# A change to a kernel

A Trainium2 kernel in raw Bass. Each change is traced through the code before it is run; then its result is given, and at the end why.

## The inputs

From the reference program:

~~~python
D_MODEL = 1024
BATCH = 1
SEQ = 256
DEPTH = 1
N_MIXERS = 2
D_RNN = 1280
LRU_BLOCKS = 16
LRU_BLOCK_W = D_RNN // LRU_BLOCKS
CONV_W = 4
LRU_C = 8.0
N_HEADS = 16
N_KV_HEADS = 4
HEAD_DIM = 64
GROUP = N_HEADS // N_KV_HEADS
WINDOW = 128
ATT_BLOCK = WINDOW
Q_DIM = N_HEADS * HEAD_DIM
KV_DIM = N_KV_HEADS * HEAD_DIM
QKV_DIM = Q_DIM + 2 * KV_DIM
N_GROUPS = 4
EXPERTS_PER_GROUP = 8
N_EXPERTS = N_GROUPS * EXPERTS_PER_GROUP
TOP_K = 2
D_EXPERT = 512
MOE_BLOCK = 128
ALPHA = (2 * DEPTH) ** 0.25
BETA = (8 * DEPTH) ** -0.25
LN_EPS = 1e-5
N_REC_LAYERS = (DEPTH + N_MIXERS - 1) // N_MIXERS
N_ATT_LAYERS = DEPTH // N_MIXERS
DEPTH_2 = 2
ALPHA_2 = (2 * DEPTH_2) ** 0.25
BETA_2 = (8 * DEPTH_2) ** -0.25
N_A = (DEPTH_2 + 1) // 2
N_B = DEPTH_2 // 2
D_FF = 2816
ML_HEADS = 4
ML_DQK = D_MODEL // (2 * ML_HEADS)
ML_DV = D_MODEL // ML_HEADS
ML_QK = ML_HEADS * ML_DQK
ML_PROJ = 2 * ML_QK + 2 * D_MODEL + 4 * ML_HEADS
CHUNK = 64
N_Q_HEADS = D_MODEL // HEAD_DIM
BLOCK = 128
def setup_inputs(seed=0):
    out = dict(first_inputs(seed))
    for name, value in second_inputs(seed + 1).items():
        if name != "x":
            out[name + "_2"] = value
    return out
def setup_inputs(seed=0):
    import zlib
    import numpy as np
    out = dict(_drawn_inputs(seed))
    spreads = {}
    factors = {'rec_conv_b': 2.821,
     'rec_b_r': 34.006,
     'rec_b_i': 26.102,
     'moe_b_group': 4.853,
     'moe_b_expert': 4.93,
     'ml_norm_g_2': 26.488,
     'at_sink_2': 31.648}
    for name, (base, spread) in spreads.items():
        noise = np.random.default_rng([zlib.crc32(name.encode()), seed]).standard_normal(out[name].shape)
        drawn = base * np.exp(spread * noise) if base else spread * noise
        out[name] = __import__('jax').numpy.asarray(drawn.astype(out[name].dtype))
    for name, factor in factors.items():
        out[name] = (out[name] * factor).astype(out[name].dtype)
    return out
~~~

## The kernel

This version passes the check below. Parts that the changes do not touch are left out, as marked.

~~~python
from contextlib import ExitStack
import numpy as np
import concourse.bass as bass
from concourse import mybir
F32 = mybir.dt.float32
F32R = mybir.dt.float32r
I32 = mybir.dt.int32
ALU = mybir.AluOpType
ACT = mybir.ActivationFunctionType
AX_X = mybir.AxisListType.X
P = 128
T = 256
TT = T // P
D = 1024
KT = D // P
HALF = 512
D_RNN, BW, CONV = 1280, 80, 4
CH = D_RNN // P
GROUPS = CH // 2
PERIOD = int(np.lcm(BW, P)) // P
def gate_tiles():
    tiles, col = [], 0
    for c in range(PERIOD):
        lo, hi, row = c * P, c * P + P, [(c, 0, P)]
# ... lines 25 to 30 left out
        for a, first, rows in row:
# ... lines 32 to 34 left out
GATE_TILES, GATE_COLS = gate_tiles()
ALPHA = 2.0 ** 0.25
EPS = 1e-5
NG, EPG, NE = 4, 8, 32
C = 64
SLOTS = 2 * T
BLOCKS = T // C
ALPHA_2 = 4.0 ** 0.25
FF, FSTEP = 2816, 256
NSTEP = FF // FSTEP
MLH, DQK, DV = 4, 128, 256
NH, HD, NKV = 16, 64, 4
WINDOW = 128
NEG = -1e30
UNIT = 2048
RING = 12
N_LN = 8
WARM = (0, 8)
SPLIT_NORMS = (1, 3, 4, 6)
NORM_AFTER = (2, 4, 5, 7)
class Own:
    def __init__(self, eng, sem):
        self.eng, self.sem, self.n = eng, sem, 0
    def did(self, ins):
        ins.then_inc(self.sem, 1)
        self.n += 1
        return self.n
    def then(self, ins):
        self.eng.wait_ge(self.sem, self.did(ins))
def build(nc, A, out):
    ctx = ExitStack()
    with ctx:
        def sb(name, shape, dt=F32):
            return ctx.enter_context(nc.sbuf_tensor(name, shape, dt))
        def sem(name):
            return ctx.enter_context(nc.semaphore(name))
        ring = sb("ring", [P, RING, UNIT])
        arena_at = nc.sbuf_base
        arena = sb("arena", [P, 6 * UNIT])
        split = [[nc.alloc_sbuf_tensor_at(f"split_{kind}_{part}", [P, UNIT], F32R,
                                          offset=arena_at + (2 * j + i) * UNIT * 4)
                  for i, part in enumerate(("hi", "lo"))] for j, kind in enumerate("gud")]
        x_tok = sb("x_tok", [P, TT, D])
        xT = sb("xT", [P, KT, T])
        parts_at = nc.sbuf_base
        x_parts = sb("x_parts", [P, 2 * KT * T])
        x_hi, x_lo = [nc.alloc_sbuf_tensor_at(f"x_{part}", [P, KT, T], F32R, offset=parts_at + i * KT * T * 4)
                      for i, part in enumerate(("hi", "lo"))]
        h_hi = sb("h_hi", [P, 2, 2, T], F32R)
        h_lo = sb("h_lo", [P, 2, 2, T], F32R)
        work = sb("work", [P, 4 * T])
        silu = work[:, 0:2 * T].rearrange("p (a t) -> p a t", a=2)
        h_raw = work[:, 2 * T:].rearrange("p (a t) -> p a t", a=2)
        gb_row = sb("gb_row", [P, 2, D])
        ident = sb("ident", [P, P])
        upper = sb("upper", [P, P])
        lower = sb("lower", [P, P])
        strict = sb("strict", [P, P])
# ... lines 93 to 102 left out
        bank = [ctx.enter_context(nc.psum_tensor(f"bank{i}", [P, HALF], F32)) for i in range(8)]
# ... lines 104 to 112 left out
        UR = 3 * GROUPS
        UA = 2 * RING
        UM = 6 * NE
        def unit_view(n, k):
            return unit(n).rearrange("p (k n) -> p k n", k=k)
        recA_used = sem("recA_used")
        block = ctx.enter_context(nc.Block())
        G = {}
# ... lines 121 to 123 left out
                                          "t", "y", "const", "q")}
        buf = lambda a: [arena[:, a + g * 512:a + g * 512 + 512].rearrange("p (b t) -> p b t", b=2)
                         for g in range(2)]
        xp = [arena[:, g * 518:g * 518 + 518].rearrange("p (b t) -> p b t", b=2) for g in range(2)]
        xc = arena[:, 1040:1040 + CH * T].rearrange("p (n t) -> p n t", n=CH)
        th_r, th_i, root, rec_b, h_b = buf(3600), buf(4624), buf(5648), buf(6672), buf(7696)
        gelu = arena[:, 8720:8720 + CH * T].rearrange("p (n t) -> p n t", n=CH)
        lam_q = sb("lam_q", [P, 12, CH])
        mo = {n: sem("moe_" + n) for n in (
            "logit", "e1", "e2", "exp1", "exp2", "assign", "rank", "pos", "gath", "gath_ev", "start", "xe",
            "ha", "hb", "silu", "h", "tr", "hT", "y", "ysb", "h0", "diag", "rows", "rows_sb", "sel", "comb")}
        xs = arena[:, 0:KT * 768].rearrange("p (k s) -> p k s", k=KT)
        onehot = arena[:, 6144:7168].rearrange("p (t s) -> p t s", t=TT)
        xe = [arena[:, 7168 + i * 512:7680 + i * 512].rearrange("p (k c) -> p k c", k=KT) for i in range(2)]
        sil_e, h_e = arena[:, 8192:8704], arena[:, 8704:9216]
        hT_e = [arena[:, 9216 + i * 256:9472 + i * 256].rearrange("p (k c) -> p k c", k=4) for i in range(2)]
        y_e = [arena[:, 9728 + i * 512:10240 + i * 512] for i in range(2)]
        rows_b = arena[:, 10752:11776].rearrange("p (v t) -> p v t", v=4)
        rows_diag = arena[:, 8192:9216].rearrange("p (v t j) -> p v t j", v=4, t=TT)
        pick_e = [arena[:, 11776 + i * 256:12032 + i * 256] for i in range(2)]
        route_w = sb("route_w", [P, KT, NG + NE])
        route_b = sb("route_b", [P, NG + NE])
        RT = work
        iota_s = sb("iota_s", [P, SLOTS])
# ... lines 148 to 150 left out
        def rt(a, *shape):
            n = int(np.prod(shape))
            v = RT[:, a:a + n]
            if len(shape) == 2:
                return v.rearrange("p (a b) -> p a b", b=shape[1])
            if len(shape) == 3:
                return v.rearrange("p (a b c) -> p a b c", b=shape[1], c=shape[2])
            return v
# ... lines 159 to 171 left out
        v_pos = [rt(680, TT), rt(682, TT)]
# ... lines 173 to 180 left out
        def sync_program(sp):
            sp.dma_start(x_tok[:], A["x"][0].rearrange("(t p) d -> p t d", p=P)).then_inc(s_x, 16)
            for n in range(UR):
                if n == GROUPS:
# ... lines 185 to 213 left out
            def first_free(slot):
                if slot >= UR - RING:
                    sp.wait_ge(recA_used, slot + 1)
                    sp.sem_inc(landed[slot], 16)
                elif slot < UR - RING - 1:
                    sp.wait_ge(recA_used, RING + slot + 1)
                else:
                    sp.wait_ge(G["ln_in"], 2 * TT)
# ... lines 222 to 225 left out
                    def free(j, p=p):
                        if j < 4:
                            sp.wait_ge(mo["ha"] if j < 2 else mo["hb"], 2 * it + p - 1)
                        else:
                            sp.wait_ge(mo["y"], 2 * it + p - 1)
# ... lines 231 to 237 left out
            for t in range(TT):
                for hf in range(2):
                    h = slice(hf * HALF, (hf + 1) * HALF)
                    sp.wait_ge(G["ln_half"], 4 * (N_LN - 1) + 2 * t + hf + 1)
                    sp.dma_start(rows[t][:, h], x_tok[:, t, h]).then_inc(s_out, 16)
            sp.wait_ge(s_out, 64)
        in2 = [A["ffn_w_in_2"][l, i].rearrange("(k p) n -> p k n", p=P) for l in range(2) for i in range(2)]
# ... lines 245 to 259 left out
        FIRST = UA + UM
# ... lines 261 to 275 left out
        def add_columns(name, w, c, used, n):
            for j in range(2):
                at_unit[name, n + j] = FIRST + len(units)
                units.append((4, w[:, 4 * j:4 * j + 4, c * 512:(c + 1) * 512], used))
            return n + 2
        def add_rows(name, w, n, L):
            for j in range(4):
                at_unit[name, n + j] = FIRST + len(units)
                units.append((2, w[:, 2 * j:2 * j + 2, :], (G["ln_in"], 4 * L + 4)))
# ... lines 285 to 296 left out
        def unit_used(n):
            if n < FIRST:
                e, j = (n - UA) // 6, (n - UA) % 6
                return (mo["ha"] if j < 2 else mo["hb"] if j < 4 else mo["y"]), e + 1
            return units[n - FIRST][2]
        def later_loads(sp):
            for n in range(FIRST, FIRST + len(units)):
                k, src, _ = units[n - FIRST]
                sp.wait_ge(*unit_used(n - RING))
                sp.dma_start(unit_view(n, k), src).then_inc(landed[n % RING], 16)
        def here(eng, n):
            eng.wait_ge(landed[n % RING], 16 * (n // RING + 1))
        ov = {n: sem("ov_" + n) for n in ("load", "xe", "h", "silu", "hm", "tr", "hT", "y", "ysb", "sel", "comb")}
        def each_overflow(eng):
            with eng.Fori(1, BLOCKS) as b:
                with eng.Fori(0, NE) as e:
                    yield (b - 1) * NE + e, b, e
        def overflow_loads(sp):
            sp.wait_ge(mo["y"], NE)
            for n, b, e in each_overflow(sp):
                sp.wait_ge(ov["y"], n + 1)
                for j in range(6):
                    w = (w1, w3)[j % 2] if j < 4 else w2
                    k0, kn = (4 * (j // 2), 4) if j < 4 else (2 * (j - 4), 2)
                    src = w[bass.ds(e, 1), :, k0:k0 + kn, :].rearrange("e p k f -> (e p) k f")
                    sp.dma_start(unit_view(j, kn), src).then_inc(ov["load"], 16)
# ... lines 323 to 366 left out
        def norm_pool(pool, L):
            g_src, b_src, s = (A["ln_g"], A["ln_b"], L) if L < 2 else (A["ln_g_2"], A["ln_b_2"], L - 2)
            gs = g_src.rearrange("l s d -> (l s) d")[s:s + 1, :]
            bs = b_src.rearrange("l s d -> (l s) d")[s:s + 1, :]
            if L > 0:
                pool.wait_ge(G["ln_half"], 4 * L)
            pool.dma_start(gb_row[:, 0, :], gs.broadcast_to((P, D))).then_inc(s_gbrow, 16)
            pool.dma_start(gb_row[:, 1, :], bs.broadcast_to((P, D))).then_inc(s_gbrow, 16)
            for t in range(TT):
                pool.wait_ge(G["ln_var"], 2 * L + t + 1)
                nc.gpsimd.tensor_tensor(rstd[:, t:t + 1], var_eps[:, t:t + 1], neg_half[:, 0:1], ALU.pow) \
                    .then_inc(G["ln_rstd"], 1)
        def norm_dve(dve, own, L, alpha):
            def residual(t, hf):
                dve.wait_ge(G["ln_in"], 4 * L + 2 * t + hf + 1)
                v = x_tok[:, t, hf * HALF:(hf + 1) * HALF]
                own.then(nc.vector.scalar_tensor_tensor(out=v, in0=v, scalar=alpha, in1=bank[2 * t + hf][:],
                                                        op0=ALU.mult, op1=ALU.add))
                own.did(nc.vector.bn_stats(stats[:, t, hf, :], v))
            def moments(t):
                dve.wait_ge(own_dve, own.n)
                own.then(nc.vector.bn_aggr(mean_var[:, t, :], stats[:, t, :, :].rearrange("p a b -> p (a b)")))
                nc.vector.tensor_scalar(var_eps[:, t:t + 1], mean_var[:, t, 1:2], EPS, None, ALU.add).then_inc(G["ln_var"], 1)
            def centred(t, hf):
                h = slice(hf * HALF, (hf + 1) * HALF)
                own.did(nc.vector.scalar_tensor_tensor(out=x_tok[:, t, h], in0=x_tok[:, t, h], scalar=mean_var[:, t, 0:1],
                                                       in1=gb_row[:, 0, h], op0=ALU.subtract, op1=ALU.mult))
            def scaled(t, hf):
                h = slice(hf * HALF, (hf + 1) * HALF)
                dve.wait_ge(own_dve, own.n)
                dve.wait_ge(G["ln_rstd"], 2 * L + t + 1)
                nc.vector.scalar_tensor_tensor(out=x_tok[:, t, h], in0=x_tok[:, t, h], scalar=rstd[:, t:t + 1],
                                               in1=gb_row[:, 1, h], op0=ALU.mult, op1=ALU.add).then_inc(G["ln_half"], 1)
            if L > 0:
                dve.wait_ge(G["ln_half"], 4 * L)
            residual(0, 0)
            residual(0, 1)
# ... lines 404 to 419 left out
                    nc.vector.tensor_tensor(x_lo[:, 4 * b:4 * b + 4, t * P:(t + 1) * P], turned(t, b),
                                            x_hi[:, 4 * b:4 * b + 4, t * P:(t + 1) * P].bitcast(F32), ALU.subtract) \
                        .then_inc(G["ln_lo"], 1)
        def turned(t, b):
            return bank[4 + 2 * t + b][:].rearrange("p (k j) -> p k j", k=4)
        def norm_evac_act(act, L):
            to = x_hi if L in SPLIT_NORMS else xT
            for t in range(TT):
                for b in range(2):
                    act.wait_ge(G["ln_tr"], 4 * L + 2 * t + b + 1)
                    nc.scalar.activation(to[:, 4 * b:4 * b + 4, t * P:(t + 1) * P], turned(t, b), ACT.Copy).then_inc(G["ln_evac"], 1)
        def keep_warm(pe, n):
            for i in range(n):
                nc.tensor.matmul(bank[7][:, 0:P], ident[:], ident[:], start=True, stop=True)
        def norm_pe(pe, L):
            for t in range(TT):
                keep_warm(pe, WARM[t])
                for k in range(KT):
                    if k % 4 == 0:
                        pe.wait_ge(G["ln_half"], 4 * L + 2 * t + k // 4 + 1)
                    i = nc.tensor.transpose(bank[4 + 2 * t + k // 4][:, (k % 4) * P:(k % 4 + 1) * P],
                                            x_tok[:, t, k * P:(k + 1) * P], ident[:])
                    if k % 4 == 3:
                        i.then_inc(G["ln_tr"], 1)
        def xT_ready(pe, L):
            pe.wait_ge(G["ln_evac"], 4 * (L + 1))
# ... lines 446 to 457 left out
        GATE_PIECES = 2 * len(pieces)
        def columns(n, o):
            for b in range(2):
                for k in range(KT):
                    i = nc.tensor.matmul(o[:, b * T:(b + 1) * T], unit_view(n, KT)[:, k, b * P:(b + 1) * P],
                                         xT[:, k, :], start=(k == 0), stop=(k == KT - 1))
            i.then_inc(recA_used, 1)
# ... lines 465 to 530 left out
        def rec_act(act):
            for b in (0, 2):
                act.wait_ge(s_xT0, b + 1)
                nc.scalar.activation(xT[:, 2 * b:2 * b + 2, :], bank[b][:].rearrange("p (a t) -> p a t", a=2), ACT.Copy).then_inc(s_xT0b, 1)
            for g in range(GROUPS):
                act.wait_ge(recA_used, g + 1)
# ... lines 537 to 540 left out
            for g in range(GROUPS + 2):
                if g < GROUPS:
# ... lines 543 to 547 left out
                    nc.scalar.activation(xp[g % 2][:, :, CONV - 1:], bank[(GROUPS + g) % 2][:].rearrange("p (b t) -> p b t", b=2),
                                         ACT.Copy).then_inc(r["x_sb"], 1)
                if g >= 2:
                    q = g - 2
# ... lines 552 to 636 left out
        def moe_pe(pe):
# ... lines 638 to 640 left out
            for t in range(TT):
                for k in range(KT):
                    i = nc.tensor.matmul(lgp[:, t, :], xT[:, k, t * P:(t + 1) * P], route_w[:, k, :],
                                         start=(k == 0), stop=(k == KT - 1))
            i.then_inc(mo["logit"], 1)
            pe.wait_ge(mo["assign"], 1)
            rk = bank[1][:, 0:64].rearrange("p (t n) -> p t n", t=TT)
            nc.tensor.matmul(rk[:, 0, :], strict[:], A12[:, 0, :], start=True, stop=True)
            nc.tensor.matmul(rk[:, 1, :], strict[:], A12[:, 1, :], start=True, stop=False)
            nc.tensor.matmul(rk[:, 1, :], ones[:], A12[:, 0, :], start=False, stop=True)
            nc.tensor.matmul(bank[2][:, 0:NE], ones[:], A12[:, 0, :], start=True, stop=False)
            nc.tensor.matmul(bank[2][:, 0:NE], ones[:], A12[:, 1, :], start=False, stop=True).then_inc(mo["rank"], 1)
            pe.wait_ge(mo["pos"], 1)
            for k in range(KT):
                for t in range(TT):
                    i = nc.tensor.matmul(bank[k][:], x_tok[:, t, k::KT], onehot[:, t, :],
                                         start=(t == 0), stop=(t == TT - 1))
                i.then_inc(mo["gath"], 1)
            pe.wait_ge(mo["gath_ev"], KT)
            pe.wait_ge(mo["diag"], 1)
            for j in range(2):
                i = nc.tensor.matmul(bank[j][:], ones[:], rows_diag[:, 2 * j:2 * j + 2].rearrange("p v t j -> p (v t j)"),
                                     start=True, stop=True)
            i.then_inc(mo["rows"], 1)
            pe.wait_ge(mo["rows_sb"], 2)
            pe.wait_ge(mo["h0"], 1)
            def hidden(e, p, count):
                pe.wait_ge(mo["xe"], e + 1)
                for k in range(KT):
                    for j in range(2):
                        n = 6 * p + 2 * (k // 4) + j
                        if k % 4 == 0:
                            pe.wait_ge(landed[n], count)
                        i = nc.tensor.matmul(bank[4 + p][64 * j:64 * j + 64, :], xe[p][:, k, :], unit_view(n, 4)[:, k % 4, :],
                                             start=(k == 0), stop=(k == KT - 1))
                    if k % 4 == 3:
                        i.then_inc(mo["ha"] if k < 4 else mo["hb"], 1)
            def down(e, p, count):
                pe.wait_ge(mo["hT"], e + 1)
                for k in range(4):
                    n = 6 * p + 4 + k // 2
                    if k % 2 == 0:
                        pe.wait_ge(landed[n], count)
                    for j in range(2):
                        i = nc.tensor.matmul(bank[6][64 * j:64 * j + 64, :], hT_e[p][:, k, :],
                                             unit_view(n, 2)[:, k % 2, j * HALF:(j + 1) * HALF], start=(k == 0), stop=(k == 3))
                i.then_inc(mo["y"], 1)
            def turn(e, p):
                pe.wait_ge(mo["h"], e + 1)
                for k in range(4):
                    i = nc.tensor.transpose(bank[7][:, k * P:(k + 1) * P], h_e[:, k::4], ident[:])
                i.then_inc(mo["tr"], 1)
            def combine(e, p, first=False, last=False):
                pe.wait_ge(mo["ysb"], e + 1)
                pe.wait_ge(mo["sel"], e + 1)
                for t in range(TT):
                    for j in range(2):
                        i = nc.tensor.matmul(bank[2 * t + j][:], pick_e[p][64 * j:64 * j + 64, t * P:(t + 1) * P],
                                             y_e[p][64 * j:64 * j + 64, :], start=first, stop=last, skip_group_check=True)
                        if last:
                            i.then_inc(G["ln_in"], 1)
                if not last:
                    i.then_inc(mo["comb"], 1)
# ... lines 704 to 720 left out
            with pe.If(over > C):
# ... lines 722 to 724 left out
                for n, b, e in each_overflow(pe):
                    pe.wait_ge(ov["xe"], n + 1)
                    pe.wait_ge(ov["load"], 96 * (n + 1))
                    for k in range(KT):
# ... lines 729 to 744 left out
                    pe.wait_ge(ov["sel"], n + 1)
                    for t in range(TT):
                        for j in range(2):
                            i = nc.tensor.matmul(bank[2 * t + j][:], pick_e[0][64 * j:64 * j + 64, t * P:(t + 1) * P],
                                                 y_e[0][64 * j:64 * j + 64, :], start=False, stop=False, skip_group_check=True)
                    i.then_inc(ov["comb"], 1)
            combine(NE - 1, 1, last=True)
        def moe_dve(dve, own):
            th = own.then
            dve.wait_ge(mo["logit"], 1)
            lgp = bank[0][:, 0:128].rearrange("p (t n) -> p t n", t=TT)[:, :, 0:NG + NE]
            for t in range(TT):
                own.did(nc.vector.tensor_tensor(lg[:, t, :], lgp[:, t, :], route_b[:], ALU.add))
            dve.wait_ge(own_dve, own.n)
            gl = lg[:, :, 0:NG]
            el = [lg[:, t, NG:].rearrange("p (g i) -> p g i", g=NG) for t in range(TT)]
            th(nc.vector.tensor_reduce(v_gmax, gl, AX_X, ALU.max))
            for t in range(TT):
                i = nc.vector.tensor_scalar(g_e[:, t, :], gl[:, t, :], v_gmax[:, t:t + 1], None, ALU.subtract)
            i.then_inc(mo["e1"], 1)
            def first_max(dst, values, vmax, n):
                for t in range(TT):
                    own.did(nc.vector.scalar_tensor_tensor(out=dst[:, t, :], in0=values[:, t, :], scalar=vmax[:, t:t + 1],
                                                           in1=i_8m[:, 0:n], op0=ALU.is_ge, op1=ALU.mult))
                dve.wait_ge(own_dve, own.n)
                th(nc.vector.tensor_reduce(v_m, dst, AX_X, ALU.min))
                for t in range(TT):
                    own.did(nc.vector.tensor_scalar(dst[:, t, :], dst[:, t, :], v_m[:, t:t + 1], None, ALU.is_equal))
                dve.wait_ge(own_dve, own.n)
# ... lines 774 to 784 left out
            first_max(oh[1], e_c, v_v2, EPG)
            nc.vector.tensor_tensor(v_ed, v_v2, v_v1, ALU.subtract).then_inc(mo["e2"], 1)
            for kk in range(2):
                for t in range(TT):
# ... lines 789 to 792 left out
            a12 = A12.rearrange("p t n -> p (t n)")
            nc.vector.tensor_tensor(a12, flat(A1[0]), flat(A1[1]), ALU.add).then_inc(mo["assign"], 1)
            dve.wait_ge(mo["exp1"], 1)
            th(nc.vector.tensor_reduce(v_gsum, g_e, AX_X, ALU.add))
            th(nc.vector.reciprocal(v_ggate, v_gsum))
            dve.wait_ge(mo["exp2"], 1)
            th(nc.vector.tensor_scalar(v_p1, v_ed, 1.0, None, ALU.add))
            th(nc.vector.reciprocal(v_p1, v_p1))
            th(nc.vector.tensor_tensor(gates[0], v_p1, v_ggate, ALU.mult))
            th(nc.vector.tensor_tensor(gates[1], v_ed, gates[0], ALU.mult))
            dve.wait_ge(mo["rank"], 1)
            rk = v_rank
            own.did(nc.vector.tensor_copy(rk, bank[1][:, 0:64].rearrange("p (t n) -> p t n", t=TT)))
# ... lines 806 to 810 left out
            nc.vector.tensor_copy(start_i[0:1, NE:NE + 1], cmax[0:1, :]).then_inc(mo["start"], 1)
            for t in range(TT):
                own.did(nc.vector.tensor_tensor(v_q[:, t, :], rk[:, t, :], v_start, ALU.add))
            dve.wait_ge(own_dve, own.n)
            for kk in range(2):
                th(nc.vector.tensor_tensor(v_t, v_q, A1[kk].rearrange("p t g i -> p t (g i)"), ALU.mult))
                th(nc.vector.tensor_reduce(v_pos[kk], v_t, AX_X, ALU.add))
            for t in range(TT):
                th(nc.vector.tensor_scalar(onehot[:, t, :], iota_s[:], v_pos[0][:, t:t + 1], None, ALU.is_equal))
                i = nc.vector.scalar_tensor_tensor(out=onehot[:, t, :], in0=iota_s[:], scalar=v_pos[1][:, t:t + 1],
                                                   in1=onehot[:, t, :], op0=ALU.is_equal, op1=ALU.add)
            i.then_inc(mo["pos"], 1)
            own.did(nc.vector.memset(xs[:, :, SLOTS:], 0.0))
            for k in range(1, KT, 2):
                dve.wait_ge(mo["gath"], k + 1)
                nc.vector.tensor_copy(xs[:, k, 0:SLOTS], bank[k][:]).then_inc(mo["gath_ev"], 1)
            for v, val in enumerate((v_pos[0], v_pos[1], gates[0], gates[1])):
                i = nc.vector.tensor_tensor(rows_diag[:, v], ident[:].unsqueeze(1).broadcast_to((P, TT, P)),
                                            val.unsqueeze(2).broadcast_to((P, TT, P)), ALU.mult)
            i.then_inc(mo["diag"], 1)
            for b in range(BLOCKS):
                own.did(nc.vector.tensor_scalar(place[:, b, :], v_start, slot_p, float(C * b), ALU.add, ALU.add))
                own.did(nc.vector.tensor_scalar(v_full, v_cnt, float(-C * b), slot_p, ALU.add, ALU.is_gt))
                dve.wait_ge(own_dve, own.n)
                th(nc.vector.scalar_tensor_tensor(out=place[:, b, :], in0=place[:, b, :], scalar=1.0, in1=v_full,
                                                  op0=ALU.add, op1=ALU.mult))
                th(nc.vector.tensor_scalar(place[:, b, :], place[:, b, :], -1.0, None, ALU.add))
            dve.wait_ge(mo["rows"], 1)
            for j in range(2):
                nc.vector.tensor_copy(rows_b[:, 2 * j:2 * j + 2, :], bank[j][:].rearrange("p (v t) -> p v t", v=2)) \
                    .then_inc(mo["rows_sb"], 1)
            nc.vector.memset(h_e[0:64, :], 0.0).then_inc(mo["h0"], 1)
            dve.wait_ge(mo["rows_sb"], 2)
            def select(e, p):
                at_e = place[:, 0, e:e + 1] if isinstance(e, int) else place[:, 0, bass.ds(e, 1)]
                nc.vector.scalar_tensor_tensor(out=pick_e[p], in0=rows_b[:, 0, :], scalar=at_e, in1=rows_b[:, 2, :],
                                               op0=ALU.is_equal, op1=ALU.mult).then_inc(own_sel, 1)
                nc.vector.scalar_tensor_tensor(out=sel_tmp, in0=rows_b[:, 1, :], scalar=at_e, in1=rows_b[:, 3, :],
                                               op0=ALU.is_equal, op1=ALU.mult).then_inc(own_sel, 1)
            def select_sum(p, s):
                nc.vector.tensor_tensor(pick_e[p], pick_e[p], sel_tmp, ALU.add).then_inc(s, 1)
            def expert(e, p, first=False):
                if not first:
                    dve.wait_ge(mo["comb"], e - 1)
                select(e, p)
                dve.wait_ge(own_sel, 2 * e + 2)
                select_sum(p, mo["sel"])
                dve.wait_ge(mo["silu"], e + 1)
                nc.vector.tensor_tensor(h_e[64:128, :], sil_e[64:128, :], bank[4 + p][64:128, :], ALU.mult).then_inc(mo["h"], 1)
                dve.wait_ge(mo["tr"], e + 1)
                nc.vector.tensor_copy(hT_e[p], bank[7][:].rearrange("p (k c) -> p k c", k=4)[:, :, C:]).then_inc(mo["hT"], 1)
# ... lines 862 to 867 left out
            with dve.If(over > C):
                dve.wait_ge(mo["comb"], NE - 1)
                for n, b, e in each_overflow(dve):
                    dve.wait_ge(ov["comb"], n + 1)
                    at_b = place.rearrange("p b e -> p (b e)")[:, bass.ds(n + NE, 1)]
                    nc.vector.scalar_tensor_tensor(out=pick_e[0], in0=rows_b[:, 0, :], scalar=at_b, in1=rows_b[:, 2, :],
                                                   op0=ALU.is_equal, op1=ALU.mult).then_inc(own_sel, 1)
                    nc.vector.scalar_tensor_tensor(out=sel_tmp, in0=rows_b[:, 1, :], scalar=at_b, in1=rows_b[:, 3, :],
                                                   op0=ALU.is_equal, op1=ALU.mult).then_inc(own_sel, 1)
                    dve.wait_ge(own_sel, 2 * NE + 2 * n + 2)
                    select_sum(0, ov["sel"])
                    dve.wait_ge(ov["silu"], n + 1)
                    nc.vector.tensor_tensor(h_e[64:128, :], sil_e[64:128, :], bank[4][64:128, :], ALU.mult).then_inc(ov["hm"], 1)
                    dve.wait_ge(ov["tr"], n + 1)
                    nc.vector.tensor_copy(hT_e[0], bank[7][:].rearrange("p (k c) -> p k c", k=4)[:, :, C:]).then_inc(ov["hT"], 1)
            ffn_first_dve(dve, 0)
        def moe_act(act):
            act.wait_ge(mo["e1"], 1)
            nc.scalar.activation(g_e, g_e, ACT.Exp).then_inc(mo["exp1"], 1)
            act.wait_ge(mo["e2"], 1)
            nc.scalar.activation(v_ed, v_ed, ACT.Exp).then_inc(mo["exp2"], 1)
            for k in range(0, KT, 2):
                act.wait_ge(mo["gath"], k + 1)
                nc.scalar.activation(xs[:, k, 0:SLOTS], bank[k][:], ACT.Copy).then_inc(mo["gath_ev"], 1)
            def gate(e, p):
                act.wait_ge(mo["hb"], e + 1)
                nc.scalar.activation(sil_e[64:128, :], bank[4 + p][0:64, :], ACT.Silu).then_inc(mo["silu"], 1)
            def keep(e, p, first=False):
                act.wait_ge(mo["y"], e + 1)
                if not first:
                    act.wait_ge(mo["comb"], e - 1)
                nc.scalar.activation(y_e[p], bank[6][:], ACT.Copy).then_inc(mo["ysb"], 1)
            gate(0, 0)
            gate(1, 1)
# ... lines 902 to 912 left out
            with act.If(over > C):
                act.wait_ge(mo["comb"], NE - 1)
                for n, b, e in each_overflow(act):
                    act.wait_ge(ov["h"], n + 2)
                    nc.scalar.activation(sil_e[64:128, :], bank[4][0:64, :], ACT.Silu).then_inc(ov["silu"], 1)
                    act.wait_ge(ov["y"], n + 2)
                    act.wait_ge(ov["comb"], n + 1)
                    nc.scalar.activation(y_e[0], bank[6][:], ACT.Copy).then_inc(ov["ysb"], 1)
        def moe_pool(pool, own):
            pool.wait_ge(mo["start"], 1)
            pool.wait_ge(mo["gath_ev"], KT)
            def pick(e, p):
                at = pool.value_load(start_i[0:1, bass.ds(e, 1)] if not isinstance(e, int) else start_i[0:1, e:e + 1],
                                     min_val=0, max_val=SLOTS)
                nc.gpsimd.tensor_copy(xe[p], xs[:, :, bass.ds(at, C)]).then_inc(mo["xe"], 1)
            pick(0, 0)
            pick(1, 1)
            with pool.Fori(1, NE // 2) as it:
                for p in range(2):
                    pool.wait_ge(mo["hb"], 2 * it + p - 1)
                    pick(2 * it + p, p)
            over = pool.value_load(start_i[0:1, NE:NE + 1])
            with pool.If(over > C):
                pool.wait_ge(mo["hb"], NE)
                for n, b, e in each_overflow(pool):
                    pool.wait_ge(ov["h"], n + 1)
                    at = pool.value_load(start_i[0:1, bass.ds(e, 1)], min_val=0, max_val=SLOTS)
                    nc.gpsimd.tensor_copy(xe[0], xs[:, :, bass.ds(at + C * b, C)]).then_inc(ov["xe"], 1)
        pairs = ((0, 0), (0, 1), (1, 0))
        xp_ = (x_hi, x_lo)
        hp_ = (h_hi, h_lo)
        def slots(f):
            return (split[1], split[0], split[2]) if f == 2 else (split[0], split[1], split[2])
        def place_of(f, kind, s_):
            return slots(f)[0 if kind == 2 and s_ == NSTEP - 1 else kind]
        def up_bank(kind, s_):
            return bank[kind if s_ == 0 else 4 + 2 * (s_ % 2) + kind]
        def slot_free(act, f, kind, s_):
            if kind == 2 and s_ == NSTEP - 1:
                act.wait_ge(f_mm[0], NSTEP * (f + 1))
            elif kind == 2 and s_ > 0:
                act.wait_ge(f_mm[2], (NSTEP - 2) * f + s_)
            elif s_ > 0:
                act.wait_ge(f_mm[kind], NSTEP * f + s_)
            elif f > 0 and kind > 0:
                act.wait_ge(G["ln_in"], 4 * (NORM_AFTER[f - 1] + 1))
            elif f > 0:
                act.wait_ge(f_mm[1], NSTEP * f)
        def split_act(act, f, kind, s_):
            n = at_unit["f", f, kind, s_]
            here(act, n)
            slot_free(act, f, kind, s_)
            nc.scalar.activation(place_of(f, kind, s_)[0][:], unit(n), ACT.Copy).then_inc(f_hi[kind], 1)
        def split_dve(dve, f, kind, s_):
            n = at_unit["f", f, kind, s_]
            dve.wait_ge(f_hi[kind], NSTEP * f + s_ + 1)
            hi, lo = place_of(f, kind, s_)
            nc.vector.tensor_tensor(lo[:], unit(n), hi[:].bitcast(F32), ALU.subtract) \
                .then_inc(f_lo[kind], 1)
        def ffn_first_act(act, f):
            split_act(act, f, 0, 0)
        def ffn_first_dve(dve, f):
            split_dve(dve, f, 0, 0)
        def ffn_act(act, f):
            split_act(act, f, 1, 0)
            for s_ in range(NSTEP):
# ... lines 979 to 985 left out
                act.wait_ge(f_h, c + 1)
                nc.scalar.activation(h_hi[:, s_ % 2], h_raw, ACT.Copy).then_inc(f_hhi, 1)
                if s_ < NSTEP - 1:
                    split_act(act, f, 1, s_ + 1)
                    split_act(act, f, 2, s_)
        def ffn_dve(dve, f):
            split_dve(dve, f, 1, 0)
            for s_ in range(NSTEP):
# ... lines 994 to 1003 left out
                dve.wait_ge(f_hhi, c + 1)
                nc.vector.tensor_tensor(h_lo[:, s_ % 2], h_raw, h_hi[:, s_ % 2].bitcast(F32), ALU.subtract).then_inc(f_hlo, 1)
                if s_ < NSTEP - 1:
                    split_dve(dve, f, 1, s_ + 1)
                    split_dve(dve, f, 2, s_)
        def ffn_pe(pe, f, L):
# ... lines 1010 to 1027 left out
            def up(kind, s_, c):
                pe.wait_ge(f_lo[kind], c + 1)
                for m in range(2):
                    for k in range(KT):
                        for j, (a, b) in enumerate(pairs):
                            w = place_of(f, kind, s_)[a][:, k * FSTEP + m * P:k * FSTEP + (m + 1) * P]
                            i = nc.tensor.matmul(up_bank(kind, s_)[:, m * T:(m + 1) * T], w, xp_[b][:, k, :],
                                                 start=(k == 0 and j == 0), stop=(k == KT - 1 and j == 2))
                i.then_inc(f_mm[kind], 1)
            def down(s_, c, first=False):
                weights = place_of(f, 2, s_)
                pe.wait_ge(f_hlo, c + 1)
                pe.wait_ge(f_lo[2], c + 1)
                for t in range(TT):
                    for k in range(2):
                        for j, (a, b) in enumerate(pairs):
                            for hf in range(2):
                                w = weights[b][:, k * D + hf * HALF:k * D + (hf + 1) * HALF]
                                i = nc.tensor.matmul(bank[2 * t + hf][:], hp_[a][:, s_ % 2, k, t * P:(t + 1) * P], w,
                                                     start=(first and k == 0 and j == 0), stop=False)
                i.then_inc(f_mm[2], 1)
# ... lines 1049 to 1084 left out
        MS = sb("ml_small", [P, 192])
# ... lines 1086 to 1097 left out
        def ms(a, *shape):
            n = int(np.prod(shape))
            v = MS[:, a:a + n]
            return v.rearrange("p (a b) -> p a b", b=shape[1]) if len(shape) == 2 else \
                v.rearrange("p (a b c) -> p a b c", b=shape[1], c=shape[2]) if len(shape) == 3 else v
# ... lines 1103 to 1113 left out
        AS = sb("at_small", [P, 192])
# ... lines 1115 to 1120 left out
        ML_U = lambda n: at_unit["ml", n]
        def ml_pe(pe):
# ... lines 1123 to 1129 left out
            def heads(u0, banks, s):
                for j in range(2):
                    here(pe, ML_U(u0 + j))
                for h in range(MLH):
                    for k in range(KT):
                        w = unit_view(ML_U(u0 + k // 4), 4)[:, k % 4, h * P:(h + 1) * P]
                        i = nc.tensor.matmul(bank[banks[h // 2]][:, (h % 2) * T:(h % 2) * T + T], w, xT[:, k, :],
                                             start=(k == 0), stop=(k == KT - 1))
                    if h % 2:
                        i.then_inc(s, 1)
            def rows(u0, banks, s, free):
                for hf in range(2):
                    for j in range(2):
                        here(pe, ML_U(u0 + 2 * hf + j))
                    for t in range(TT):
                        if free and free[2 * hf + t]:
                            pe.wait_ge(*free[2 * hf + t])
                        for k in range(KT):
                            w = unit_view(ML_U(u0 + 2 * hf + k // 4), 4)[:, k % 4, :]
                            i = nc.tensor.matmul(bank[banks[2 * hf + t]][:], xT[:, k, t * P:(t + 1) * P], w,
                                                 start=(k == 0), stop=(k == KT - 1))
                        i.then_inc(s, 1)
# ... lines 1152 to 1174 left out
            def scores(h):
                for t in range(TT):
                    i = nc.tensor.matmul(bank[2 + h % 2][:, t * T:(t + 1) * T], q_T[:, h, t * P:(t + 1) * P], k_T[:, h, :],
                                         start=True, stop=True)
                i.then_inc(ml["s"], 1)
# ... lines 1180 to 1198 left out
            branch_out(pe, h_tok, "ml", 12, 0)
        def branch_out(pe, rows, name, u0, m):
            for k in range(KT):
                for t in range(TT):
# ... lines 1203 to 1232 left out
            def exps(h):
                act.wait_ge(ml["nm"], h + 1)
                for t in range(TT):
                    for d in range(2):
                        nc.scalar.activation(Wb[h % 2][:, t, d, :], Wb[h % 2][:, t, d, :], ACT.Exp,
                                             bias=n_m[h % 2][:, t, d:d + 1])
                nc.scalar.activation(floor[h % 2], floor[h % 2], ACT.Exp).then_inc(ml["exp"], 1)
# ... lines 1240 to 1357 left out
        def ml_pool(pool, own):
            own.did(nc.gpsimd.memset(mask, 0.0))
            pool.wait_ge(own_pool, own.n)
            nc.gpsimd.affine_select(out=mask[:, 0, :], in_=mask[:, 0, :], compare_op=ALU.is_ge, fill=NEG, base=P,
                                    pattern=[[-1, 3 * P]], channel_multiplier=1).then_inc(ml["mask"], 1)
            nc.gpsimd.affine_select(out=mask[:, 1, :], in_=mask[:, 1, :], compare_op=ALU.is_ge, fill=NEG, base=-P,
                                    pattern=[[1, 3 * P]], channel_multiplier=-1).then_inc(ml["mask"], 1)
            for h in range(MLH):
                pool.wait_ge(ml["ve"], h + 1)
                nc.gpsimd.tensor_tensor(rs4, ve4, neg_half[:, 0:TT], ALU.pow).then_inc(ml["rs"], 1)
# ... lines 1368 to 1370 left out
        NSB = 3
# ... lines 1372 to 1377 left out
        AT_U = lambda n: at_unit["at", n]
# ... lines 1379 to 1405 left out
            def scores(h):
                if h == 0:
                    pe.wait_ge(at["ka"], 1)
                    pe.wait_ge(at["kd"], 1)
                c, r0, g = h // 2, (h % 2) * HD, h // 4
                pe.wait_ge(at["qa"] if c // 2 % 2 == 0 else at["qd"], c // 4 + 1)
                for t in range(TT):
                    i = nc.tensor.matmul(bank[h % 2][:, t * T:(t + 1) * T], qa_T[r0:r0 + HD, c, t * P:(t + 1) * P],
                                         ka_T[r0:r0 + HD, g, :], start=True, stop=True)
                i.then_inc(at["s"], 1)
            def turn(h):
                if h == 0:
                    pe.wait_ge(at["vd"], 1)
                    pe.wait_ge(at["qa"], 2)
                    pe.wait_ge(at["qd"], 2)
                pe.wait_ge(at["p"], h + 1)
                if h >= 2:
                    pe.wait_ge(at["pt"], h - 1)
                for s_ in range(TT):
                    for t in range(TT):
                        i = nc.tensor.transpose(bank[2 + h % 2][:, s_ * T + t * P:s_ * T + t * P + P],
                                                pr[h % NSB][:, t, s_ * P:(s_ + 1) * P], ident[:])
                i.then_inc(at["tr"], 1)
            def mix(h):
                g = h // 4
                pe.wait_ge(at["pt"], h + 1)
                if h % 4 == 0 and g >= 2:
                    pe.wait_ge(at["oe"], g - 1)
                ob = bank[4 + g % 2][:].rearrange("p (t h d) -> p t h d", t=TT, h=4)
                for t in range(TT):
                    for s_ in range(TT):
                        i = nc.tensor.matmul(ob[:, t, h % 4, :], pa_T[h % 2][:, s_, t * P:(t + 1) * P],
                                             va_t[:, s_, g * HD:(g + 1) * HD], start=(s_ == 0), stop=(s_ == 1))
                i.then_inc(at["o"], 1)
# ... lines 1440 to 1456 left out
            def evac(h):
                act.wait_ge(at["tr"], h + 1)
                if h >= 2:
                    act.wait_ge(at["o"], h - 1)
                nc.scalar.activation(pa_T[h % 2], bank[2 + h % 2][:].rearrange("p (s j) -> p s j", s=TT), ACT.Copy).then_inc(at["pt"], 1)
# ... lines 1462 to 1493 left out
            def finish(g):
                dve.wait_ge(at["sum"], g + 1)
                h4 = slice(4 * g, 4 * g + 4)
                th(nc.vector.tensor_tensor(a_rec[:, :, h4], a_sum[:, :, h4], a_ds[:, :, h4], ALU.add))
                th(nc.vector.reciprocal(a_rec[:, :, h4], a_rec[:, :, h4]))
                dve.wait_ge(at["o"], 4 * g + 4)
                for t in range(TT):
                    i = nc.vector.tensor_tensor(o_tok[:, t, g * 256:(g + 1) * 256].rearrange("p (h d) -> p h d", h=4),
                                                bank[4 + g % 2][:, t * T:(t + 1) * T].rearrange("p (h d) -> p h d", h=4),
                                                a_rec[:, t, h4].unsqueeze(2).broadcast_to((P, 4, HD)), ALU.mult)
                i.then_inc(at["oe"], 1)
# ... lines 1505 to 1530 left out
        def at_pool(pool, own):
            nc.gpsimd.iota(dist, pattern=[[-1, 3 * P]], base=P, channel_multiplier=1,
                           allow_small_or_imprecise_dtypes=True).then_inc(at["iota"], 1)
# ... lines 1534 to 1594 left out
        def _(sp):
            sync_program(sp)
        @block.gpsimd
        def _(pool):
            pool_program(pool)
_INS = ['x', 'rec_w_in', 'rec_conv_w', 'rec_conv_b', 'rec_w_r', 'rec_b_r', 'rec_w_i', 'rec_b_i', 'rec_lambda',
# ... lines 1601 to 1603 left out
def kernel(**inputs):
# ... lines 1605 to 1610 left out
    for name in _INS:
        a = _np.ascontiguousarray(inputs[name])
        arrays[f"in_{name}_dram"] = a
        args[name] = nc.dram_tensor(f"in_{name}_dram", a.shape, _mybir.dt.from_np(a.dtype), kind="ExternalInput").ap()
    out = nc.dram_tensor("out_0_dram", (1, T, D), F32, kind="ExternalOutput").ap()
# ... lines 1616 to 1619 left out
~~~

## The check

Each version is built for the chip and then run in the instruction-level simulator with its race detector on. The run must end, and the outputs must be finite and agree with the reference within bounds. A version can fail by a data race, a semaphore race, a deadlock, NaN or inf, wrong values, a read of memory that it has not written, or a refusal by the build. The simulator fills memory that was never written with NaN and refuses most reads of bytes that still belong to an earlier tile.

## Change 1, to the kernel above

~~~diff
--- before.py
+++ after.py
@@ -80,6 +80,8 @@
         x_parts = sb("x_parts", [P, 2 * KT * T])
         x_hi, x_lo = [nc.alloc_sbuf_tensor_at(f"x_{part}", [P, KT, T], F32R, offset=parts_at + i * KT * T * 4)
                       for i, part in enumerate(("hi", "lo"))]
+        xt_hi, xt_lo = [nc.alloc_sbuf_tensor_at(f"xt_{part}", [P, TT, D], F32R, offset=parts_at + i * TT * D * 4)
+                        for i, part in enumerate(("hi", "lo"))]
         h_hi = sb("h_hi", [P, 2, 2, T], F32R)
         h_lo = sb("h_lo", [P, 2, 2, T], F32R)
         work = sb("work", [P, 4 * T])
@@ -130,10 +132,10 @@
         gelu = arena[:, 8720:8720 + CH * T].rearrange("p (n t) -> p n t", n=CH)
         lam_q = sb("lam_q", [P, 12, CH])
         mo = {n: sem("moe_" + n) for n in (
-            "logit", "e1", "e2", "exp1", "exp2", "assign", "rank", "pos", "gath", "gath_ev", "start", "xe",
+            "logit", "xt_hi", "xt_lo", "pos1", "e1", "e2", "exp1", "exp2", "assign", "rank", "pos", "gath", "gath_ev", "start", "xe",
             "ha", "hb", "silu", "h", "tr", "hT", "y", "ysb", "h0", "diag", "rows", "rows_sb", "sel", "comb")}
         xs = arena[:, 0:KT * 768].rearrange("p (k s) -> p k s", k=KT)
-        onehot = arena[:, 6144:7168].rearrange("p (t s) -> p t s", t=TT)
+        onehot = nc.alloc_sbuf_tensor_at("onehot", [P, TT, SLOTS], F32R, offset=arena_at + 6144 * 4)
         xe = [arena[:, 7168 + i * 512:7680 + i * 512].rearrange("p (k c) -> p k c", k=KT) for i in range(2)]
         sil_e, h_e = arena[:, 8192:8704], arena[:, 8704:9216]
         hT_e = [arena[:, 9216 + i * 256:9472 + i * 256].rearrange("p (k c) -> p k c", k=4) for i in range(2)]
@@ -426,6 +428,10 @@
             to = x_hi if L in SPLIT_NORMS else xT
             for t in range(TT):
                 for b in range(2):
+                    if L == 0:
+                        act.wait_ge(G["ln_half"], 2 * t + b + 1)
+                        h = slice(b * HALF, (b + 1) * HALF)
+                        nc.scalar.activation(xt_hi[:, t, h], x_tok[:, t, h], ACT.Copy).then_inc(mo["xt_hi"], 1)
                     act.wait_ge(G["ln_tr"], 4 * L + 2 * t + b + 1)
                     nc.scalar.activation(to[:, 4 * b:4 * b + 4, t * P:(t + 1) * P], turned(t, b), ACT.Copy).then_inc(G["ln_evac"], 1)
         def keep_warm(pe, n):
@@ -651,19 +657,20 @@
             nc.tensor.matmul(bank[2][:, 0:NE], ones[:], A12[:, 0, :], start=True, stop=False)
             nc.tensor.matmul(bank[2][:, 0:NE], ones[:], A12[:, 1, :], start=False, stop=True).then_inc(mo["rank"], 1)
             pe.wait_ge(mo["pos"], 1)
+            pe.wait_ge(mo["xt_lo"], 2 * TT)
             for k in range(KT):
                 for t in range(TT):
-                    i = nc.tensor.matmul(bank[k][:], x_tok[:, t, k::KT], onehot[:, t, :],
-                                         start=(t == 0), stop=(t == TT - 1))
+                    for n, part in enumerate((xt_hi, xt_lo)):
+                        i = nc.tensor.matmul(bank[k][:], part[:, t, k::KT], onehot[:, t, :],
+                                             start=(t == 0 and n == 0), stop=(t == TT - 1 and n == 1))
                 i.then_inc(mo["gath"], 1)
-            pe.wait_ge(mo["gath_ev"], KT)
+            pe.wait_ge(mo["gath_ev"], 2)
             pe.wait_ge(mo["diag"], 1)
             for j in range(2):
                 i = nc.tensor.matmul(bank[j][:], ones[:], rows_diag[:, 2 * j:2 * j + 2].rearrange("p v t j -> p (v t j)"),
                                      start=True, stop=True)
             i.then_inc(mo["rows"], 1)
-            pe.wait_ge(mo["rows_sb"], 2)
-            pe.wait_ge(mo["h0"], 1)
+            pe.wait_ge(mo["gath_ev"], KT)
             def hidden(e, p, count):
                 pe.wait_ge(mo["xe"], e + 1)
                 for k in range(KT):
@@ -686,11 +693,15 @@
                                              unit_view(n, 2)[:, k % 2, j * HALF:(j + 1) * HALF], start=(k == 0), stop=(k == 3))
                 i.then_inc(mo["y"], 1)
             def turn(e, p):
+                if isinstance(e, int) and e == 0:
+                    pe.wait_ge(mo["h0"], 1)
                 pe.wait_ge(mo["h"], e + 1)
                 for k in range(4):
                     i = nc.tensor.transpose(bank[7][:, k * P:(k + 1) * P], h_e[:, k::4], ident[:])
                 i.then_inc(mo["tr"], 1)
             def combine(e, p, first=False, last=False):
+                if first:
+                    pe.wait_ge(mo["rows_sb"], 2)
                 pe.wait_ge(mo["ysb"], e + 1)
                 pe.wait_ge(mo["sel"], e + 1)
                 for t in range(TT):
@@ -751,6 +762,12 @@
             combine(NE - 1, 1, last=True)
         def moe_dve(dve, own):
             th = own.then
+            for t in range(TT):
+                for b in range(2):
+                    h = slice(b * HALF, (b + 1) * HALF)
+                    dve.wait_ge(mo["xt_hi"], 2 * t + b + 1)
+                    nc.vector.tensor_tensor(xt_lo[:, t, h], x_tok[:, t, h], xt_hi[:, t, h].bitcast(F32), ALU.subtract) \
+                        .then_inc(mo["xt_lo"], 1)
             dve.wait_ge(mo["logit"], 1)
             lgp = bank[0][:, 0:128].rearrange("p (t n) -> p t n", t=TT)[:, :, 0:NG + NE]
             for t in range(TT):
@@ -817,17 +834,25 @@
                 th(nc.vector.tensor_reduce(v_pos[kk], v_t, AX_X, ALU.add))
             for t in range(TT):
                 th(nc.vector.tensor_scalar(onehot[:, t, :], iota_s[:], v_pos[0][:, t:t + 1], None, ALU.is_equal))
-                i = nc.vector.scalar_tensor_tensor(out=onehot[:, t, :], in0=iota_s[:], scalar=v_pos[1][:, t:t + 1],
-                                                   in1=onehot[:, t, :], op0=ALU.is_equal, op1=ALU.add)
-            i.then_inc(mo["pos"], 1)
-            own.did(nc.vector.memset(xs[:, :, SLOTS:], 0.0))
-            for k in range(1, KT, 2):
+                nc.vector.scalar_tensor_tensor(out=onehot[:, t, :], in0=iota_s[:], scalar=v_pos[1][:, t:t + 1],
+                                               in1=onehot[:, t, :].bitcast(F32), op0=ALU.is_equal, op1=ALU.add) \
+                    .then_inc(mo["pos" if t == TT - 1 else "pos1"], 1)
+            def gathered(k):
                 dve.wait_ge(mo["gath"], k + 1)
                 nc.vector.tensor_copy(xs[:, k, 0:SLOTS], bank[k][:]).then_inc(mo["gath_ev"], 1)
             for v, val in enumerate((v_pos[0], v_pos[1], gates[0], gates[1])):
                 i = nc.vector.tensor_tensor(rows_diag[:, v], ident[:].unsqueeze(1).broadcast_to((P, TT, P)),
                                             val.unsqueeze(2).broadcast_to((P, TT, P)), ALU.mult)
             i.then_inc(mo["diag"], 1)
+            gathered(1)
+            own.did(nc.vector.memset(xs[:, :, SLOTS:], 0.0))
+            for k in range(3, KT, 2):
+                gathered(k)
+            dve.wait_ge(mo["rows"], 1)
+            for j in range(2):
+                nc.vector.tensor_copy(rows_b[:, 2 * j:2 * j + 2, :], bank[j][:].rearrange("p (v t) -> p v t", v=2)) \
+                    .then_inc(mo["rows_sb"], 1)
+            nc.vector.memset(h_e[0:64, :], 0.0).then_inc(mo["h0"], 1)
             for b in range(BLOCKS):
                 own.did(nc.vector.tensor_scalar(place[:, b, :], v_start, slot_p, float(C * b), ALU.add, ALU.add))
                 own.did(nc.vector.tensor_scalar(v_full, v_cnt, float(-C * b), slot_p, ALU.add, ALU.is_gt))
@@ -835,11 +860,6 @@
                 th(nc.vector.scalar_tensor_tensor(out=place[:, b, :], in0=place[:, b, :], scalar=1.0, in1=v_full,
                                                   op0=ALU.add, op1=ALU.mult))
                 th(nc.vector.tensor_scalar(place[:, b, :], place[:, b, :], -1.0, None, ALU.add))
-            dve.wait_ge(mo["rows"], 1)
-            for j in range(2):
-                nc.vector.tensor_copy(rows_b[:, 2 * j:2 * j + 2, :], bank[j][:].rearrange("p (v t) -> p v t", v=2)) \
-                    .then_inc(mo["rows_sb"], 1)
-            nc.vector.memset(h_e[0:64, :], 0.0).then_inc(mo["h0"], 1)
             dve.wait_ge(mo["rows_sb"], 2)
             def select(e, p):
                 at_e = place[:, 0, e:e + 1] if isinstance(e, int) else place[:, 0, bass.ds(e, 1)]
~~~

### Trace

**Step 1. The hunks.**
- Allocation: `xt_hi`, `xt_lo`, [P, 2, 1024] F32R, at `parts_at` plus 0 and 8192 bytes.
- Semaphores `xt_hi`, `xt_lo`, `pos1` are added. `onehot` becomes an F32R tensor at `arena_at + 6144 * 4`.
- `norm_evac_act`: for L == 0, four ACT copies `x_tok` -> `xt_hi`.
- `moe_pe` gather: four F32R matmuls per bank instead of two, behind `xt_lo` >= 4.
- `moe_pe` rows: the wait before it falls from `gath_ev` >= 8 to >= 2. The `gath_ev` >= 8 wait moves behind it. The `rows_sb` and `h0` waits move into `combine` and `turn`.
- `moe_dve` start: four subtractions into `xt_lo`.
- `moe_dve` middle: onehot is read through a bitcast, with increments on `pos1` and `pos`. The diag products move before `gathered(1)`, then the memset and k = 3, 5, 7. The `rows_b` copies and `h_e` memset move ahead of the `place` loop.

**Step 2. Do the new tensors fit their bytes?** `x_parts` holds 2·8·256 = 4096 floats, 16384 bytes. Each `xt` part holds 2·1024 = 2048 floats, 8192 bytes, so the pair ends exactly at the end of `x_parts`. `onehot` takes floats 6144 to 7168. `xs` ends at 8·768 = 6144 and `xe[0]` starts at 7168. `onehot` overlaps neither, and no space is added beyond three semaphores. Whether left-out recurrent code uses `x_parts` cannot be seen.

**Step 3. Are the `xt_hi` writes ordered after `x_tok`?** ACT waits `ln_half` >= 2t + b + 1, giving 1, 2, 3, 4. PE takes the same halves at `4 * L + 2 * t + k // 4 + 1`, also 1 to 4. Each count names the half that is then read. DVE waits `mo["xt_hi"]` at 1 to 4, incremented by ACT alone, before it reads `xt_hi` for the subtraction. PE waits `xt_lo` >= 4, incremented by DVE alone. Each `xt_lo` increment follows an `xt_hi` wait, so both parts are complete when PE reads them.

**Step 4. Does a cycle arise at the norm?** ACT's extra wait is on `ln_half`, which DVE produces without needing ACT's evacuation in the printed lines. PE's transposes wait on `ln_half` too. DVE reaches `moe_dve` after the norm and waits for ACT copies that depend only on `ln_half`. The chain runs one way.

**Step 5. Operands of the gather.** `part[:, t, k::KT]` has 128 columns with step 8, F32R; the moving operand is `onehot[:, t, :]`, 512 columns, F32R; the output is one whole bank of 512 fp32. Start is true only for t = 0, n = 0 and stop only for t = 1, n = 1, so four products form one group. The values are hi + lo times 0 or 1, so precision stays near fp32. The second onehot instruction reads what the first wrote, and `th` waits between them. `pos` sits on the last DVE write. `pos1` has no printed waiter and exists as a completion for t = 0.

**Step 6. The rows product and its new wait.** Now PE does:
`pe.wait_ge(mo["gath_ev"], 2)`
`pe.wait_ge(mo["diag"], 1)`
then matmuls into `bank[0]` and `bank[1]`.
Which copies must be finished? `bank[0]` is read by ACT for k = 0; `bank[1]` is read by DVE in `gathered(1)`.

Who increments `gath_ev`? ACT, in `for k in range(0, KT, 2)`, for k = 0, 2, 4, 6. DVE, in `gathered(k)`, for k = 1, 3, 5, 7. Eight increments come from two engines on one semaphore.

**Step 7. Which increments can meet the value 2?**
- ACT k = 0 waits `gath` >= 1, then gives one increment.
- ACT k = 2 waits `gath` >= 3, then gives another.
- DVE k = 1 waits `gath` >= 2, then gives one.

The pair {ACT 0, DVE 1} is the intended one. The pair {ACT 0, ACT 2} also reaches 2. Is ACT 2 held behind DVE 1? ACT waits only on `gath`, which PE increments. PE, in the gather loop, waits for nothing from DVE between k = 0 and k = 7. So nothing makes ACT 2 come after DVE 1.

**Step 8. Does `diag` close the gap?** DVE issues the four `rows_diag` products and increments `diag` on the last, and only after that runs `gathered(1)`. `diag` = 1 therefore says nothing about the copy of `bank[1]`. Under the old wait of KT = 8, all eight increments were required, so it did not matter which engine came first. With 2 out of 8 it does.

The consequence is that the j = 1 matmul may write `bank[1]` while or before DVE reads it for `xs[:, 1, 0:SLOTS]`. On the likely timing DVE's copy may be early enough, but the order is not given by any semaphore. The fault exists independently of the timing: the value 2 can be met by different sets of increments.

**Step 9. Remaining places.** `sil_e` overlaps `rows_diag`; ACT writes it after `hb` >= 1, incremented by a matmul after the rows matmuls, and the Trainium skill page on TensorE states that matmuls complete in program order. `h_e[0:64]` is zeroed after `rows` >= 1. `turn` waits `h0` when e is the integer 0; its first call is in lines left out. `combine` with `first` waits `rows_sb` >= 2 before writing `bank[0]` and `bank[1]`; that call is also not printed. `hidden` writes banks 4 and 5 behind `gath_ev` >= 8, where all eight increments are needed. DVE's `rows` wait depends on `gath_ev` 2 and `diag`, both available by then, so no deadlock follows. The `place` loop still precedes `select`.

**Step 10. Weighing.** The allocations, the split and the moved `h0` and `rows_sb` waits hold on the printed lines. The fault is `pe.wait_ge(mo["gath_ev"], 2)` on a semaphore that ACT and DVE both increment without mutual order. The ambiguous wait is met before the write to `bank[1]` that it fails to protect, so a semaphore race is expected to be reported first, with the PSUM data race on `bank[1]` second in rank.

Verdict before the run: it fails with a semaphore race (chance of passing: 6 in 100).

### Result

The version failed with a semaphore race.

~~~text
SemaphoreRace: PE (I-463) waits for semaphore $149 moe_gath_ev >= 2, which can be met by Activation (I-5382) (incremented it to 1), DVE (I-6654) (incremented it to 2) and also by Activation (I-5382) (incremented it to 1), Activation (I-5384) (incremented it to 3): on hardware the wait may pass after either.
~~~

## Trying a fix

Step 7 found this fault. PE (I-463) waits for `moe_gath_ev` >= 2: Activation (I-5382) with DVE (I-6654) is the wanted pair, Activation (I-5384) the stray one. The `gath_ev` wait lowered from KT to 2 set it off; counting each engine's copies apart names both banks' readers.

~~~diff
--- before.py
+++ after.py
@@ -133,5 +133,5 @@
         lam_q = sb("lam_q", [P, 12, CH])
         mo = {n: sem("moe_" + n) for n in (
-            "logit", "xt_hi", "xt_lo", "pos1", "e1", "e2", "exp1", "exp2", "assign", "rank", "pos", "gath", "gath_ev", "start", "xe",
+            "logit", "xt_hi", "xt_lo", "pos1", "e1", "e2", "exp1", "exp2", "assign", "rank", "pos", "gath", "gath_ev", "gath_dv", "start", "xe",
             "ha", "hb", "silu", "h", "tr", "hT", "y", "ysb", "h0", "diag", "rows", "rows_sb", "sel", "comb")}
         xs = arena[:, 0:KT * 768].rearrange("p (k s) -> p k s", k=KT)
@@ -665,5 +665,6 @@
                                              start=(t == 0 and n == 0), stop=(t == TT - 1 and n == 1))
                 i.then_inc(mo["gath"], 1)
-            pe.wait_ge(mo["gath_ev"], 2)
+            pe.wait_ge(mo["gath_ev"], 1)
+            pe.wait_ge(mo["gath_dv"], 1)
             pe.wait_ge(mo["diag"], 1)
             for j in range(2):
@@ -671,5 +672,6 @@
                                      start=True, stop=True)
             i.then_inc(mo["rows"], 1)
-            pe.wait_ge(mo["gath_ev"], KT)
+            pe.wait_ge(mo["gath_ev"], KT // 2)
+            pe.wait_ge(mo["gath_dv"], KT // 2)
             def hidden(e, p, count):
                 pe.wait_ge(mo["xe"], e + 1)
@@ -840,5 +842,5 @@
             def gathered(k):
                 dve.wait_ge(mo["gath"], k + 1)
-                nc.vector.tensor_copy(xs[:, k, 0:SLOTS], bank[k][:]).then_inc(mo["gath_ev"], 1)
+                nc.vector.tensor_copy(xs[:, k, 0:SLOTS], bank[k][:]).then_inc(mo["gath_dv"], 1)
             for v, val in enumerate((v_pos[0], v_pos[1], gates[0], gates[1])):
                 i = nc.vector.tensor_tensor(rows_diag[:, v], ident[:].unsqueeze(1).broadcast_to((P, TT, P)),
@@ -941,5 +943,6 @@
         def moe_pool(pool, own):
             pool.wait_ge(mo["start"], 1)
-            pool.wait_ge(mo["gath_ev"], KT)
+            pool.wait_ge(mo["gath_ev"], KT // 2)
+            pool.wait_ge(mo["gath_dv"], KT // 2)
             def pick(e, p):
                 at = pool.value_load(start_i[0:1, bass.ds(e, 1)] if not isinstance(e, int) else start_i[0:1, e:e + 1],
~~~

Each semaphore now has one producer: count 1 means ACT's copy of `bank[0]` or DVE's copy of `bank[1]`, and count 4 means that engine's last copy. Pool and `hidden` still wait for all eight. One semaphore is added and no SBUF. A left-out wait for `gath_ev` >= KT would deadlock, though none is likely. A second fault could sit in the shared `x_parts` bytes or in the left-out callers of `turn` and `combine`, so a pass is likely but not certain. Chance of passing: 84 in 100.

The patched version passed the check.

The run confirms that each wait now counts one engine's copies and that no left-out wait for the old total of `gath_ev` blocks the kernel, which the forecast had guessed. It does not test the five hunks apart, and the patched version was not run on a chip. The patch cures the fault, and the rows matmuls may still start before all eight copies are done. It costs one more semaphore.

## Why change 1 failed

Where every increment adds 1, as here, and the waiter knew of none of them before, an increment that a wait did not count is safe only when it is ordered after the wait or after the increments that the wait counted. ACT's copy of bank 2 is ordered after neither. Before the change, `KT` = 8 needed all eight increments, so it did not matter whose came first.

A chip can be harmed: the j = 1 matmul can write `bank[1]` while or before DVE reads it. The Trainium skill page on PSUM gives an error and mostly wrong data for a TensorE write against a VectorE read of one bank and quadrant.

The trace in hindsight. The verdict before the run was right, and steps 6 to 8 decided it. Step 7 left one set out: DVE's copies for k = 1 and k = 3 also reach 2, which leaves `bank[0]` unguarded; the message does not name it. The race on `bank[1]` that step 10 ranked second cannot arise in the patched version, because `gath_dv` >= 1 can come only after DVE's copy for k = 1, and `gath_ev` >= 1 guards `bank[0]` in the same way. Step 4 is wrong that the ACT copies depend only on `ln_half`: from the second on, each also follows ACT's wait on `ln_tr` for the evacuation before it, which PE's transposes raise. The printed transposes wait only on `ln_half`, so its conclusion stands. Steps 2, 4 and 9 rested partly on left-out lines: other use of `x_parts`, the rest of the norm, and the first calls of `turn` and `combine`. The patched version passed, which settles those doubts for the simulator.

To carry over. When a wait takes a partial count of a semaphore whose increments are not all ordered among themselves, list every set of increments that can reach that count before the wait passes, and check that there is only one such set and that it includes the ones that the work after the wait depends on.
